# Two modulated mixer blocks: attention, Fourier mixing, gated delta rule, feed-forward

A Trainium2 kernel in raw Bass, and a series of changes to it. Each change is traced through the code, then its result is given.

The kernel walks a list `stream` that holds the weight pieces of the projections: each of these is loaded into a `RAW` buffer, split into a rounded part in `HI` and a remainder in `LO`, and multiplied on PE into one of eight PSUM banks. When a unit's sum is complete, `u.after` starts a generator job that evacuates the bank and does the normalisation, attention, gating or recurrence on AC, DV and GP, with its own matmuls on PE. Jobs take tiles and banks from a `Store` and give them back with tokens, each a counter, a value and an expected time. `Queue.wait` turns a token into a semaphore wait, so tokens alone order the engines, and each engine finally plays its own recorded list. The modulation vectors in `MOD` are built from further items of `stream` (weight pieces of kinds S and M, and F, which finishes a sum of M pieces) that are interleaved with the projections.

## The inputs

The reference program's inputs, by name, type and shape:

~~~text
x: float32 [1, 256, 2048]
c: float32 [1, 2048]
ctx: float32 [1, 256, 2048]
c_ctx: float32 [2048]
w_ada: float32 [1, 2048, 6144]
b_ada: float32 [1, 6144]
norm_g: float32 [1, 2048]
w_in: float32 [1, 2048, 9216]
q_norm_g: float32 [1, 128]
k_norm_g: float32 [1, 128]
w_proj_a: float32 [1, 1536, 2048]
w_proj_b: float32 [1, 512, 2048]
w_out: float32 [1, 2048, 2048]
final_g: float32 [2048]
c_2: float32 [1, 2048]
w_mod_2: float32 [1, 2048, 12288]
b_mod_2: float32 [1, 12288]
norm1_w_2: float32 [1, 2048]
w_in_2: float32 [1, 2048, 18464]
q_norm_w_2: float32 [1, 128]
k_norm_w_2: float32 [1, 128]
conv_w_2: float32 [1, 4, 6144]
a_log_2: float32 [1, 16]
dt_bias_2: float32 [1, 16]
o_norm_w_2: float32 [1, 128]
p_a_2: float32 [1, 2048, 2048]
p_b_2: float32 [1, 2048, 2048]
w_out_2: float32 [1, 2048, 2048]
norm2_w_2: float32 [1, 2048]
w_gate_2: float32 [1, 2048, 5632]
w_up_2: float32 [1, 2048, 5632]
w_down_2: float32 [1, 5632, 2048]
~~~

## The kernel

This version passes the check below. Parts that the changes do not touch are left out, as marked.

~~~python
from collections import deque
from contextlib import ExitStack
import numpy as np
import concourse.bass as bass
from concourse import mybir
ACT = mybir.ActivationFunctionType
ALU = mybir.AluOpType
AX = mybir.AxisListType
F32 = mybir.dt.float32
F32R = mybir.dt.float32r
BF16 = mybir.dt.bfloat16
I32 = mybir.dt.int32
EPS = 1e-6
QS = 128 ** -0.5
NR, NH, NL = 7, 5, 4
HEADS = 5
S_PLACE = (1, 7), (1, 7), (2, 7), (2, 15), (3, 7), (3, 11), (3, 15), (4, 11), (4, 15), (4, 15)
V_LATE, Z_LATE = 1, 1
R_Q, R_GATE, R_OUT, R_MIX, R_PROJ, R_FF = 1.08, 1.08, 1.0, 0.3, 1.0, 1.0
CALLS = 4
MARGIN = 1.2
AHEAD = 3
LOADS = 8
C_C, C_CC, C_C2, C_BADA, C_NG, C_FG, C_BMOD, C_N1, C_N2 = 0, 16, 32, 48, 96, 112, 128, 224, 240
C_QG, C_KG, C_QN, C_KN, C_ON, C_SEL, C_EPS, C_E2, C_CONV = 256, 257, 258, 259, 260, 261, 263, 264, 272
N_COLS = C_CONV + 192
M_SX, M_AX, M_SC, M_AC, M_GATE, M_MOD, M_A1, M_A2, M_ON, M_FG = 0, 1, 2, 3, 4, 5, 11, 12, 13, 14
K_ID, K_ONE, K_CT, K_ST, K_DFT, K_CS = 0, 128, 256, 512, 768, 1792
N_K1 = 2048
K_TRI, K_TRII, K_MASK, K_M1, K_MNEG, K_SBM = 256, 384, 512, 1280, 1536, 1792
N_K2 = 1920
class Count:
    def __init__(self, handle):
        self.handle, self.value = handle, 0
    def add(self, n, when):
        self.value += n
        return [(self, self.value, when)]
def expected(tokens):
    return max((t[2] for t in tokens), default=0.0)
class Queue:
    def __init__(self, done, tail):
        self.ops, self.done, self.seen, self.time, self.tail = [], done, {}, 0.0, tail
    def wait(self, tokens):
        self.time = max(self.time, expected(tokens))
        for count, value, _ in tokens:
            if self.seen.get(count, 0) < value:
                self.seen[count] = value
                self.ops.append((count, value))
# ... lines 49 to 57 left out
    def mark(self):
        return [(self.done, self.done.value, self.time)]
    def play(self, e):
        for op in self.ops:
            if isinstance(op, tuple):
                e.wait_ge(op[0].handle, op[1])
            else:
                op(e)
class Store:
    def __init__(self, items, reserve=0):
        self.free = deque((x, []) for x in items)
        self.reserve = reserve
        self.leaving, self.left = [], []
    def take(self):
        while len(self.free) <= self.reserve:
            yield None
        return self.free.popleft()
    def give(self, item, tokens):
        to = self.left if any(item is x for x in self.leaving) else self.free
        to.append((item, tokens))
    def retire(self, items):
        self.leaving = items
        old, self.free = self.free, deque()
        for x in old:
            self.give(*x)
def block_kernel(nc, src, out):
    es = ExitStack()
    sem = lambda name: Count(es.enter_context(nc.semaphore(name)))
# ... lines 86 to 88 left out
    RAW = [place(f"raw{i}", [128, 1024], F32, at + 4096 * i) for i in range(NR)]
    at += 4096 * NR
    HI = [place(f"whi{i}", [128, 1024], F32R, at + 4096 * i) for i in range(NH)]
    at += 4096 * NH
    LO = [place(f"wlo{i}", [128, 1024], F32R, at + 4096 * i) for i in range(NL)]
    at += 4096 * NL
    a_h = at
    HL = place("act", [128, 2, 2, 16, 256], F32R, at)
    H, L = HL[:, 0, :, :, :], HL[:, 1, :, :, :]
    at += 65536
    a_c = at
    XC = place("xc", [128, 16, 512], F32, a_c)
    KT = place("k_t", [128, 4, 512], F32, a_c)
    V = place("v_tok", [128, 4, 512], F32, a_c + 8192)
    PB = [place(f"prob{i}", [128, 2, 512], F32, a_c + 16384 + 4096 * i) for i in range(2)]
    PTB = [place(f"prob_t{i}", [128, 4, 256], F32, a_c + 24576 + 4096 * i) for i in range(2)]
    MHL = place("m_act", [128, 2, 16, 256], F32R, a_c)
    MH, ML = MHL[:, 0, :, :], MHL[:, 1, :, :]
    XS = place("xs", [128, 16, 256], F32, a_h + 16384)
    TX2 = [place(f"tx2_{i}", [128, 512], F32, a_c + 2048 * i) for i in range(4)]
    TX = [place(f"tx{i}", [128, 256], F32, a_c + 8192 + 1024 * i) for i in range(8)]
    MA = place("merge_a", [128, 16, 256], F32, a_c)
    OB = place("out_b", [128, 16, 256], F32, a_c + 16384)
    HR = place("h_res", [128, 16, 256], F32, a_c + 16384)
    FHL = place("ff_act", [128, 2, 6, 256], F32R, a_c)
    FH, FL = FHL[:, 0, :, :], FHL[:, 1, :, :]
    at += 32768
    ACC = place("acc", [128, 2048], F32, at)
# ... lines 117 to 120 left out
    KB = place("kb", [128, 256], BF16, a_k + 1024 + 4 * (N_K2 - 256))
    at += 8192
    COLS = place("cols", [128, N_COLS], F32, at)
    at += 4 * N_COLS
    MOD = place("mod", [128, 16, 16], F32, at)
    at += 1024
    ONER = place("one_r", [128, 128], F32R, at + 384)
    CS = place("c_split", [128, 16, 4], F32R, at)
    CA = place("c_act", [128, 2, 16], F32, at + 256)
    TRIR = place("tri_r", [128, 128], F32R, at + 384 + 512)
    at += 384 + 1024
    BETA = place("beta", [128, 2, 16], F32, at)
    G = place("g", [128, 2, 16], F32, at + 128)
    GB = place("g_bias", [128, 3, 16], F32, at + 256)
    EA = place("ea", [128, 16], F32, at + 448)
    DTB = place("dtb", [128, 16], F32, at + 512)
    at += 576
    SM = [place(f"small{i}", [128, 8], F32, at + 32 * i) for i in range(32)]
# ... lines 139 to 142 left out
    def rounded(tile):
        return next(r for t, r in zip(T2 + TX2, T2R) if t is tile)
# ... lines 145 to 147 left out
    PS = [es.enter_context(nc.psum_tensor(f"ps{i}", [128, 512], F32)) for i in range(8)]
    spill = src["spill"]
    scratch = src["scratch"]
    PE, AC, DV, GP, SP = (Queue(sem(n), tail) for n, tail in
# ... lines 152 to 164 left out
    def k2(i, n=128):
        return K2[:, i - 256:i - 256 + n]
    def size(x):
        n = 1
        for d in x.shape[1:]:
            n *= d
        return n
# ... lines 172 to 174 left out
    def ln_table():
        if table[0] != "ln":
            table[0] = "ln"
            AC.put(lambda e: e.preload_act_table_set("natural_log_exp_and_others"), [], tell=False, cost=1.28)
    def act(o, i, func, needs, scale=1.0, bias=None, accum=None):
        kw = {"scale": scale}
        load = 0.0
        if func == ACT.Ln:
            ln_table()
        elif func == ACT.Tanh and table[0] != "tanh":
            table[0], load = "tanh", 1.29
        if bias is not None:
            kw["bias"] = bias
        if accum is not None:
            kw["accum_out"] = accum
        cost = load + (0.05 if psum(i) else 0.11) + size(o) / 1210 + 0.09 * (column(scale) + column(bias) + (accum is not None))
        return AC.put(lambda e: e.activation(o, i, func, **kw), needs, cost=cost)
    def copy(o, i, needs, scale=1.0):
        return act(o, i, ACT.Copy, needs, scale=scale)
    def copy_v(o, i, needs):
        return DV.put(lambda e: e.tensor_copy(o, i), needs, cost=0.07 + size(o) * (0.00104 if psum(i) else 0.00052))
    def tt(o, a, b, op, needs, q=None):
        return (q or DV).put(lambda e: e.tensor_tensor(o, a, b, op), needs, cost=max(0.4, size(o) * 0.0036) if q else 0.07 + size(o) * 0.00104)
    def ts(o, a, s1, op0, needs, s2=None, op1=None, q=None):
        cost = 0.4 if q else (0.07 + 0.06 * column(s1) + size(o) * (0.00104 if psum(a) else 0.00052))
        if op1 is None:
            return (q or DV).put(lambda e: e.tensor_scalar(o, a, s1, None, op0), needs, cost=cost)
        return (q or DV).put(lambda e: e.tensor_scalar(o, a, s1, s2, op0, op1), needs, cost=cost)
    def stt(o, a, s, b, op0, op1, needs, accum=None):
        kw = {} if accum is None else {"accum_out": accum}
        return DV.put(lambda e: e.scalar_tensor_tensor(o, a, s, b, op0, op1, **kw), needs,
                      cost=0.07 + size(o) * 0.00104 + 0.06 * column(s))
    def mm(o, w, x, start, stop, needs=(), tell=False):
        cost = 2 * max(0.107, size(o) / 1200) if x.dtype == F32 else size(o) / 2265 + 0.005
        return PE.put(lambda e: e.matmul(o, w, x, start=start, stop=stop), needs, tell, cost)
    def flip(o, i, needs=(), tell=False):
        return PE.put(lambda e: e.transpose(o, i, ident), needs, tell, 0.109)
    def flip_blocks(o, i, needs):
        return DV.put(lambda e: e.transpose(o, i), needs, cost=0.1 + size(o) * 0.00104)
    def dma(o, i, count, needs=(), q=None):
        q = q or SP
        q.wait(needs)
        q.ops.append(lambda e: e.dma_start(o, i).then_inc(count.handle, 16))
        q.time += max(0.65, size(o) * 4 * 128 / 360e3)
        return count.add(16, q.time + 2.0)
    def lo_part(o, full, hi, needs):
        return tt(o, full, hi.bitcast(F32), ALU.subtract, needs)
    def hop(tokens):
        if expected(tokens) > PE.time + 0.05:
            yield [(c, v, when - MARGIN) for c, v, when in tokens]
# ... lines 225 to 241 left out
    def mm_lo(u, w, rhs, last, needs, tell):
        o = u.out if u.width == 512 else u.bank[:, 256:512]
        return mm(o, w, rhs[1], False, last, needs, tell=tell)
# ... lines 245 to 253 left out
    U, W = pair(0), pair(1)
# ... lines 255 to 262 left out
    def rsqrt_apart(y, v, w, needs):
        yield from hop(needs)
        r = yield from rsqrt_from(y, v, w, act(y, v, ACT.Ln, needs))
        return r
    def rsqrt_from(y, v, w, k):
        k = act(y, y, ACT.Exp, k, scale=-0.5)
        j = act(w, y, ACT.Square, k)
        yield j
        j = stt(w, v, -0.5, w, ALU.mult, ALU.mult, j)
        return stt(y, w, 1.5, y, ALU.add, ALU.mult, j + k)
# ... lines 273 to 285 left out
    def rest():
        if not step():
            later = [j[1] for j in jobs if j[1] > PE.time]
            if later:
                PE.time = min(later)
    def start(gen, n=0):
        for _ in range(n):
            next(gen)
        jobs.append([gen, 0.0])
    def result(gen):
        try:
            next(gen)
        except StopIteration as e:
            return e.value
    def settle():
        n = 0
        while jobs:
            rest()
            n += 1
            assert n < 9000, "jobs do not end"
    def grab_bank():
        n = 0
        while not banks.free:
            rest()
            n += 1
            assert n < 900, "no bank"
        return banks.free.popleft()
# ... lines 313 to 315 left out
    class Unit:
        def __init__(self, width, rhs, after, gate=None):
            self.width, self.rhs, self.after, self.gate = width, rhs, after, gate
            self.bank = None
        @property
        def out(self):
            return self.bank[:, :].rearrange("p (s t) -> p s t", s=2)
    def add(item):
        stream.append(item)
    def gemm(name, weights, pieces, rhs, after, width=256, kt0=0, gate=None):
        u = Unit(width, rhs, after, gate)
        k = 0
        n = sum(pieces)
        for p in pieces:
            add({"kind": "G", "src": weights(k, p), "cols": 128 * p, "unit": u,
                 "kts": list(range(k, k + p)), "last": n - 1, "kt0": kt0})
            k += p
        return u
# ... lines 334 to 349 left out
    def prepare(i):
        it = stream[i]
        kind = it["kind"]
        if kind in "GSB":
# ... lines 354 to 359 left out
            t = copy(hi, raw, it["in"] + (pe_free["hi", n - NH] if n >= NH else []))
            u = lo_part(lo, raw, hi, it["in"] + t + (pe_free["lo", n - NL] if n >= NL else []))
            it["hi"], it["lo"] = t, u
            raw_free[it["raw"]] = t + u
        elif kind == "M":
# ... lines 365 to 369 left out
            if kt == 0:
                t = ts(a, raw, w, ALU.mult, it["in"] + state.get(key, []) + state["c_act"])
            else:
                t = stt(a, raw, w, a, ALU.mult, ALU.add, it["in"] + state[key])
            state[key] = t
            raw_free[it["raw"]] = t
        elif kind == "F":
# ... lines 377 to 382 left out
            t = copy(hi[:, :], a, state[key] + pe_free["hi", n - NH])
            u = lo_part(lo[:, :], a, hi[:, :], t + pe_free["lo", n - NL])
            it["hi"], it["lo"] = t, u
            state[key] = t + u
    state = {}
    def piece(it):
# ... lines 389 to 393 left out
        elif kind in "SBF":
            it["pe"](it)
        if kind in "GSBF":
            step()
# ... lines 398 to 406 left out
    def run_gemm(it):
# ... lines 408 to 413 left out
                rest()
                n_ += 1
                assert n_ < 2000, "gate stays shut"
            u.bank, free = grab_bank()
            PE.wait(free)
        PE.wait(it["hi"])
        count = 0
        for j, kt in enumerate(it["kts"]):
            x, needs = ready(u.rhs, it["kt0"] + kt)
            mm_hi(u, hi[:, 128 * j:128 * j + 128], x, kt == 0, needs)
            count += 2
            if count >= CALLS:
                step()
                count = 0
        last = None
        for j, kt in enumerate(it["kts"]):
            x, needs = u.rhs(it["kt0"] + kt)
            w = lo[:, 128 * j:128 * j + 128]
            end = j == len(it["kts"]) - 1
            last = mm_lo(u, w, x, kt == it["last"], it["lo"], end)
            count += 1
            if count >= CALLS and not end:
                step()
                count = 0
        pe_free[("hi", n)] = pe_free[("lo", n)] = last
        if it["kts"][-1] == it["last"]:
            u.after(u.bank, last)
    def together(units, weights, groups=((0, 4), (4, 4), (8, 4), (12, 4))):
        units = [Unit(*u) for u in units]
        out = []
        for k, n in groups:
            m = 2 if n == 4 else 3
            out.append([{"kind": "B", "src": weights(i, m, slice(128 * k, 128 * k + 128 * n)), "shape": m, "cols": 128 * m * n,
                         "pe": run_group, "units": units[i:i + m], "kts": range(k, k + n)} for i in range(0, len(units), m)])
        return out
    def run_group(it):
        n = it["n"]
        hi, lo = HI[n % NH], LO[n % NL]
        last = None
        at = 0
        for u in it["units"]:
            if it["kts"][0] == 0:
                u.bank, free = grab_bank()
                PE.wait(free)
            for kt in it["kts"]:
                x, needs = ready(u.rhs, kt)
                w = slice(at, at + 128)
                mm_hi(u, hi[:, w], x, kt == 0, needs + it["hi"])
                last = mm_lo(u, lo[:, w], x, kt == 15, it["lo"], kt == it["kts"][-1])
                at += 128
            if kt == 15:
                u.after(u.bank, last)
            step()
        pe_free[("hi", n)] = pe_free[("lo", n)] = last
    def flow():
        n = len(stream)
        for i in range(-LOADS, n):
            if 0 <= i + LOADS < n:
                issue(i + LOADS)
            first = i >= 0 and stream[i]["kind"] == "X"
            if first:
# ... lines 475 to 482 left out
    def first_loads():
        state["cols"] = dma(COLS[:, :], src["cols"], l_cols)
    def act_c():
# ... lines 486 to 488 left out
        for i, c in enumerate((C_C, C_CC, C_C2)):
            t = act(big[:, 16 * i:16 * i + 16], col(c, 16), ACT.Tanh, cols, scale=0.5)
            t = stt(big[:, 64 + 16 * i:80 + 16 * i], big[:, 16 * i:16 * i + 16], 1.0, col(c, 16), ALU.add, ALU.mult, t)
            f = big[:, 128 + 16 * i:144 + 16 * i]
            t = ts(f, big[:, 64 + 16 * i:80 + 16 * i], 0.5, ALU.mult, t)
            if i < 2:
                h = CS[:, :, 2 * i]
                a = copy(h, f, t)
                toks += a + lo_part(CS[:, :, 2 * i + 1], f, h, a + t)
            if i != 1:
                j = 0 if i == 0 else 1
                toks += copy(CA[:, j, :], f, t)
        state["c_act"] = toks
        t = tt(MOD[:, M_FG, :], col(C_FG, 16), col(C_FG, 16), ALU.mult, cols)
        ts(MOD[:, M_FG, :], MOD[:, M_FG, :], EPS, ALU.add, t)
        t1.give(big, toks)
    GROUPS = ((0, 2), (2, 2), (4, 4), (8, 4), (12, 4))
    def s_pe(it):
        sec, j, kts = it["sec"], it["j"], it["kts"]
        c = 128 * GROUPS[j][1]
        if kts[0] == 0:
            state["rows", sec], free = grab_bank()
            PE.wait(free)
# ... lines 512 to 516 left out
        for x, w in ((0, HI[n % NH]), (1, LO[n % NL])):
            if x:
                PE.wait(it["lo"])
            for k, kt in enumerate(kts):
                last = mm(b[0:4, 0:c], CS[:, kt, :], w[:, c * k:c * k + c], kt == 0 and x == 0, kt == 15 and x == 1,
                          tell=(kt == kts[-1] and x == 1))
        pe_free[("hi", n)] = pe_free[("lo", n)] = last
        if kts[-1] == 15:
            start(s_cols(j, sec, b, last))
    def s_cols(j, sec, bank, tok):
        k, n = GROUPS[j]
        rows, f = yield from t2.take()
        t = copy(rows[0:4, 0:128 * n], bank[0:4, 0:128 * n], tok + f)
# ... lines 530 to 536 left out
        for s in range(2):
            bias = col(C_BADA + 16 * (1 - sec) + k, n)
            i = bank[:, 0:2 * n].rearrange("p (b s) -> p s b", s=2)[:, s, :]
            slot = (M_AX, M_SX)[sec] + 2 * s
            o = MOD[:, slot, k:k + n]
            t = tt(o, i, bias, ALU.add, last)
            toks += t
            if sec == 0:
# ... lines 545 to 549 left out
    def squares():
        bank, f = yield from banks.take()
        for kt in range(16):
            sq, g = yield from t2.take()
            x = XC[:, kt, :]
            if kt % 2:
                t = tt(sq[:, :], x, x, ALU.mult, state["xc"][kt // 4] + g)
            else:
                t = act(sq[:, :], x, ACT.Square, state["xc"][kt // 4] + g)
            t = mm(bank[:, :], ones, sq[:, :], kt == 0, kt == 15, t + f + state["k1"], tell=True)
            t2.give(sq, t)
        state["squares"] = bank, t
    def norm_in():
        bank, t = state["squares"]
        v, f = yield from t2.take()
        yield t
        t = ts(v[:, :], bank[:, :], 1.0 / 2048, ALU.mult, t + f, EPS, ALU.add)
        banks.give(bank, t)
        y, f = yield from t2.take()
        w, f2 = yield from t2.take()
        r = yield from rsqrt_apart(y[:, :], v[:, :], w[:, :], t + f + f2)
        t2.give(v, r)
        t2.give(w, r)
        state["r_in"] = y, r
        scale_x(0)
    def tiles_of(j):
        return range(GROUPS[j][0], sum(GROUPS[j]))
    def scale_x(j):
        y, r = state["r_in"]
        for kt in tiles_of(j):
            state["xr", kt] = tt(XC[:, kt, :], XC[:, kt, :], y[:, :], ALU.mult, r, q=GP)
        if j == len(GROUPS) - 1:
            t2.give(y, state["xr", 15])
    operand = {}
    def h_group(j):
        while ("xr", GROUPS[j][0]) not in state:
            yield None
        for kt in tiles_of(j):
            toks = []
            for s in range(2):
                u, f = yield from t1.take()
                a, b = MOD[:, M_AX + 2 * s, kt:kt + 1], MOD[:, M_SX + 2 * s, kt:kt + 1]
                x = XC[:, kt, 256 * s:256 * s + 256]
                needs = state["xr", kt] + state["mod", 0, j] + state["mod", 1, j]
                t = ts(u[:, :], x, a, ALU.mult, f + needs, b, ALU.add)
                h = act(H[:, s, kt, :], x, ACT.Identity, needs, scale=a, bias=b)
                l = tt(L[:, s, kt, :], u[:, :], H[:, s, kt, :].bitcast(F32), ALU.subtract, t + h, q=GP)
                t1.give(u, l)
                toks += h + l
            operand["u", kt] = toks
            yield None
        if j < len(GROUPS) - 1:
            scale_x(j + 1)
        else:
            state["xc_read"] = toks
    def halves(x):
        return x, x[:, 0, :], x[:, 1, :]
    def rhs_u(kt):
        return halves(HL[:, :, 0, kt, :]), operand.get(("u", kt))
    def rhs_both(kt):
        return (None, H[:, :, kt, :], L[:, :, kt, :]), operand.get(("u", kt))
    kv_tok = {}
    def swap_halves(o, i, count, needs):
        dma(o[0:64, :], i[64:128, :], count, needs)
        return dma(o[64:128, :], i[0:64, :], count)
    def k_job(kv, bank, tok):
        sq, f = yield from t2.take()
        t = act(sq[:, :], bank[:, :], ACT.Square, tok + f)
        kg, f = yield from t2.take()
        c = copy(kg[:, :], bank[:, :], f + tok, scale=col(C_KG))
        banks.give(bank, c)
        ks, f = yield from t1.take()
        cnt, fc = yield from swaps.take()
        sw = swap_halves(ks[:, 0:256], kg[:, 0:256], cnt, c + f + fc)
        yield c
        bank, f = yield from banks.take()
        t = mm(bank[:, :], ones, sq[:, :], True, True, t + f, tell=True)
        v = ts(sq[:, :], bank[:, :], 1.0 / 128, ALU.mult, t, EPS, ALU.add)
        banks.give(bank, v)
        y, f = yield from t2.take()
# ... lines 630 to 646 left out
        kv_tok["k", kv] = a + d
    def v_job(kv, bank, tok):
        vt, f = yield from t2.take()
        c = copy(vt[:, :], bank[:, :], tok + f)
        banks.give(bank, c)
        yield c
        while "xc_read" not in state:
            yield None
        bank, f = yield from banks.take()
        PE.wait(f)
        for k in range(4):
            t = flip(bank[:, 128 * k:128 * k + 128], vt[:, 128 * k:128 * k + 128], c, tell=k == 3)
        t2.give(vt, t)
        o = copy(V[:, :, 128 * kv:128 * kv + 128], bank[:, :].rearrange("p (k d) -> p k d", k=4), t + state["xc_read"])
        banks.give(bank, o)
        kv_tok["v", kv] = o
# ... lines 663 to 672 left out
    def q_job(h, bank, tok):
# ... lines 674 to 688 left out
        v, y, w, mx, su = sm[:, 0:2], sm[:, 2:4], sm[:, 4:6], sm[:, 4:6], sm[:, 6:8]
        k = ts(v, bank[:, 0:2], 1.0 / 128, ALU.mult, t + f, EPS, ALU.add)
        banks.give(bank, k)
        t1.give(sq, t)
        r = rsqrt_cols(y, v, w, k)
        r = ts(y, y, QS, ALU.mult, r, q=GP)
        yield sw
        a = tt(qg[:, 0:256], qg[:, 0:256], K1[:, K_CT:K_CT + 256], ALU.mult, c + sw)
# ... lines 697 to 705 left out
        for i in range(2):
# ... lines 707 to 711 left out
            yield from hop(m)
            e = act(p[:, i, :], bank[:, :], ACT.Exp, m + fp, scale=y[:, i:i + 1], bias=mx[:, i:i + 1], accum=su[:, i:i + 1])
            banks.give(bank, e)
        t1.give(qg, t)
# ... lines 716 to 718 left out
        for i in range(2):
            n += ts(p[:, i, :], p[:, i, :], v[:, i:i + 1], ALU.mult, k, 0.5, ALU.mult)
        small.give(sm, n)
        yield n
# ... lines 723 to 786 left out
    def tanh_job(key, bank, tok):
        w, a = yield from join(bank, tok)
        yield from hop(a)
        gate_tile[key] = w, act(w[:, :], w[:, :], ACT.Tanh, a, scale=0.5)
# ... lines 791 to 799 left out
    def merge1_a(n):
        def done(w, a):
            gate_tile["ya", n] = w, a
            yield a
        return done
# ... lines 805 to 813 left out
    def rhs_m(kt):
        return halves(MHL[:, :, kt, :]), operand.get(("m", kt))
    def rhs_p(kt):
        return halves(HL[:, :, 1, kt, :]), operand.get(("w", kt))
    def add_scaled(o, bank, g, x, needs):
        t = stt(o, bank[:, 256:512], g, x, ALU.mult, ALU.add, needs)
        return stt(o, bank[:, 0:256], g, o, ALU.mult, ALU.add, t)
# ... lines 821 to 841 left out
    def boundary1():
# ... lines 843 to 856 left out
        t = mm(other[:, m1], ones, sq[:, m1], False, True, tell=True)
        k = act(y[:, m2], bank[:, m2], ACT.Ln, tn + fy, scale=1.0 / 2048, bias=col(C_E2))
        j = ts(v[:, m2], bank[:, m2], 1.0 / 2048, ALU.mult, k + fv, EPS * EPS, ALU.add)
        banks.give(bank, j)
        root = rsqrt_from(y[:, m2], v[:, m2], w[:, m2], k + j + fw)
        next(root)
        k = ts(v[:, m1], other[:, m1], 1.0 / 2048, ALU.mult, t, EPS, ALU.add)
        banks.give(other, k)
        s1, s0 = state["sec", M_MOD + 1], state["sec", M_MOD]
# ... lines 866 to 872 left out
    def u1_job(v, y, w, kv, needs):
        yield from operands(U, "u", XS, M_A1, M_MOD, y[:, 256:512], needs)
        r1 = yield from rsqrt_apart(y[:, 0:256], v[:, 0:256], w[:, 0:256], kv)
        t2.give(v, r1)
        t2.give(w, r1)
        yield from x2_job(y, r1, operand["u", 15])
    def operands(pair, name, x, a, b, r, needs):
        late = None
        for n in range(17):
            if n < 16:
                u, f = yield from t1.take()
                t = stt(u[:, :], x[:, n, :], MOD[:, a, n:n + 1], r, ALU.mult, ALU.mult, needs + f)
                yield from hop(t)
                h = act(pair[0](n), u[:, :], ACT.Identity, t, bias=MOD[:, b, n:n + 1])
            if late:
                n_, u_, h_ = late
                l = stt(pair[1](n_), u_[:, :], MOD[:, b, n_:n_ + 1], pair[0](n_).bitcast(F32), ALU.add, ALU.subtract, h_)
                t1.give(u_, l)
                operand[name, n_] = h_ + l
# ... lines 892 to 902 left out
    def m_sum(it):
# ... lines 904 to 911 left out
        pe_free["hi", n] = pe_free["lo", n] = t
        start(m_keep(it["slot"], 8 * it["half"], it["bias"], b))
    def m_keep(slot, at, bias, b):
        d, f = yield from t2.take()
        for c in range(2):
# ... lines 917 to 926 left out
        o = MOD[:, slot, at:at + 8]
        state["sec", slot] = state.get(("sec", slot), []) + tt(o, o, col(bias + at, 8), ALU.add, done)
    def m_items():
        secs = [(M_GATE, 0, C_BADA + 32, lambda kt, h: src["w_ada"][128 * kt:128 * kt + 128, 4096 + 1024 * h:5120 + 1024 * h])]
        for s in range(6):
            secs.append((M_MOD + s, 1, C_BMOD + 16 * s,
                         lambda kt, h, s=s: src["w_mod"][128 * kt:128 * kt + 128, 2048 * s + 1024 * h:2048 * s + 1024 * h + 1024]))
        for slot, vec, bias, w in secs:
            for kt in range(16):
                for half in range(2):
                    yield {"kind": "M", "src": w(kt, half), "cols": 1024, "vec": vec, "kt": kt, "half": half}
            for half in range(2):
                yield {"kind": "F", "pe": m_sum, "slot": slot, "half": half, "bias": bias}
    m_next = m_items()
    m_credit = [0.0]
    def ms(rate):
        m_credit[0] += rate
        while m_credit[0] >= 1:
            m_credit[0] -= 1
            it = next(m_next, None)
            if it:
                add(it)
    w1 = src["w1"]
    tile1 = lambda n: lambda k, p: w1[n, :, 128 * k:128 * k + 128 * p]
    def load_first():
        state["k1"] = dma(K1[:, 0:256], src["k1"][:, 0:256], l_k1)
        state["xc"] = [dma(XC[:, 4 * i:4 * i + 4, :], src["xc"][:, 4 * i:4 * i + 4, :], l_xc[i]) for i in range(4)]
        state["one_r"] = copy(ONER[:, :], ones, state["k1"])
    def load_k1():
        state["k1"] = dma(K1[:, 256:], src["k1"][:, 256:], l_k1)
    first_loads()
    load_first()
    act_c()
    start(squares())
    settle()
    start(norm_in())
    w_ada = src["w_ada"].rearrange("(k p) n -> p k n", p=128)
    def s_group(j):
        k, n = GROUPS[j]
        c, m = 128 * n, 8 // n
        return [{"kind": "S", "src": w_ada[:, kt:kt + m, off:off + c], "shape": m, "cols": 1024, "pe": s_pe, "sec": sec, "j": j,
                 "kts": range(kt, kt + m)} for sec, off in ((0, 2048 + 128 * k), (1, 128 * k)) for kt in range(0, 16, m)]
    k_group = together([(512, rhs_both, lambda b, t, i=i: start((k_job if i < 4 else v_job)(i % 4, b, t))) for i in range(6)],
                       lambda i, m, w: w1[12 + i:12 + i + m, :, w].rearrange("u p c -> p u c"), GROUPS)
    k_group_pieces = iter([x for g in k_group for x in g])
    for j in range(len(GROUPS)):
        for i, x in enumerate(s_group(j)):
            add(x)
            for g, p in S_PLACE:
                if (g, p) == (j, i):
                    add(next(k_group_pieces))
    add({"kind": "L", "run": load_k1})
    stream.extend(k_group_pieces)
    HALVES = (8, 8)
    for i in range(2):
        gemm(f"v{i}", tile1(18 + i), HALVES, rhs_both, lambda b, t, i=i: start(v_job(2 + i, b, t)), width=512)
        ms(R_Q)
    for h in range(12):
        gemm(f"q{h}", tile1(h), HALVES, rhs_u, lambda b, t, h=h: start(q_job(h, b, t)))
        ms(R_Q)
        gemm(f"za{h}", tile1(20 + h), HALVES, rhs_u, lambda b, t, h=h: start(silu_job(("za", h), b, t)))
        ms(R_Q)
    for g in range(4):
        gemm(f"ub{g}", tile1(32 + g), HALVES, rhs_u, lambda b, t, g=g: start(fourier_job(g, b, t)))
        ms(R_Q)
        gemm(f"zb{g}", tile1(36 + g), HALVES, rhs_u, lambda b, t, g=g: start(silu_job(("zb", g), b, t)))
        ms(R_Q)
    tile_p = lambda n: lambda k, p: src["w_proj"][n, :, 128 * k:128 * k + 128 * p]
    tile_pb = lambda n: lambda k, p: src["w_proj"][n, :, 128 * (12 + k):128 * (12 + k) + 128 * p]
    def gates1(n):
        gemm(f"ga{n}", tile1(40 + n), HALVES, rhs_u, lambda b, t, n=n: start(tanh_job(("ga", n), b, t)))
        ms(R_GATE)
        gemm(f"gb{n}", tile1(56 + n), HALVES, rhs_u, lambda b, t, n=n: start(tanh_job(("gb", n), b, t)))
        ms(R_GATE)
    def projs1(n):
        gemm(f"pa{n}", tile_p(n), (6, 6), rhs_p, lambda b, t, n=n: start(gated_job(("ga", n), b, t, merge1_a(n))))
        ms(R_GATE)
        gemm(f"pb{n}", tile_pb(n), (4,), rhs_p, lambda b, t, n=n: start(gated_job(("gb", n), b, t, merge1_b(n))), kt0=12)
    for n in range(2):
        gates1(n)
    for n in range(16):
        projs1(n)
        if n + 2 < 16:
            gates1(n + 2)
    def reload_x():
        settle()
        v = src["xc"].rearrange("p k (s t) -> p k s t", s=2)
        needs = state["p_last"]
        state["xs_in"] = dma(XS[:, :, :], v[:, :, 0, :], l_misc, needs)
    def last_proj():
        state["p_last"] = PE.mark()
        reload_x()
# ... lines 1019 to 1021 left out
    for n in range(16):
        gemm(f"out{n}", tile_o("w_out")(n), HALVES, rhs_m, lambda b, t, n=n: start(out1_job(n, b, t)))
        if n < 14:
            ms(R_OUT)
    def load_k2():
        needs = state["fourier_done"] + state["attn_done"]
# ... lines 1028 to 1035 left out
    def more_tiles():
        free = PE.mark()
        for x in TX:
            t1.give(x, free)
        for x in TX2:
            t2.give(x, free)
    def sb_q(h, bank, tok):
# ... lines 1043 to 1049 left out
        yield from hop(t)
        v = ts(sq[:, :], b2[:, 0:256], 1.0 / 128, ALU.mult, t, EPS, ALU.add)
        banks.give(b2, v)
        y, f = yield from t1.take()
# ... lines 1054 to 1061 left out
    def sb_k(h, bank, tok):
# ... lines 1063 to 1072 left out
        sm, f = yield from small.take()
        k = ts(sm[:, 0:2], b2[:, 0:2], 1.0 / 128, ALU.mult, t + f, EPS, ALU.add)
        banks.give(b2, k)
        t1.give(sq, t)
        r = rsqrt_cols(sm[:, 2:4], sm[:, 0:2], sm[:, 4:6], k)
        r = ts(sm[:, 2:4], sm[:, 2:4], QS, ALU.mult, r, q=GP)
        gate_tile["kg", h] = kg, c
        gate_tile["rk", h] = sm, r
# ... lines 1081 to 1091 left out
    def sb_main(h):
        keys = [(n, h) for n in ("qn", "kg", "rk", "vt")]
        while any(k not in gate_tile for k in keys):
            yield None
        (qn, tq), (kg, tk), (sm, tr), (vt, tv) = (gate_tile.pop(k) for k in keys)
        yield tq + tk + tr
        bank, f = yield from banks.take()
        idb, neg = KB[:, 0:128], KB[:, 128:256]
        PE.wait(f + tq + tk + state["k2"])
        mm(bank[:, 0:256], kg[:, 0:128], qn[:, :], True, False)
        mm(bank[:, 0:128], idb, neg, False, True)
# ... lines 1103 to 1167 left out
    def ba_job(bank, tok):
# ... lines 1169 to 1181 left out
        b = act(BETA[:, :, :], v[:, :, 0:16], ACT.Tanh, tok, scale=0.5)
        b = ts(BETA[:, :, :], BETA[:, :, :], 0.5, ALU.mult, b, 0.5, ALU.add)
        k = f + b + state["k2"]
        for i in range(2):
# ... lines 1186 to 1188 left out
        a = act(e, e, ACT.Exp, a, scale=-1.0)
        a = act(e, e, ACT.Ln, a, bias=one)
        k = stt(l, x, 0.0, e, ALU.max, ALU.add, a)
        for i in range(2):
# ... lines 1193 to 1211 left out
    def conv_job(h, x, bank, tok):
        if x == 0:
            state["kq", h] = yield from t2.take()
        xp, f = yield from t2.take()
        z = GP.put(lambda e: e.memset(xp[:, 0:4], 0.0), f)
        yield from hop(tok + f)
        c = copy(xp[:, 4:260], bank[:, 0:256], tok + f)
# ... lines 1219 to 1222 left out
        banks.give(bank, c)
        k = ts(y[:, :], xp[:, 4:260], tap(3), ALU.mult, c + f)
        for j in (2, 1, 0):
            yield k
# ... lines 1227 to 1248 left out
    def both(x):
        return x.rearrange("p (a t) -> p a t", a=2)
    def two(x):
        return x.unsqueeze(1).to_broadcast([128, 2, x.shape[1]])
    def picked(x, s, first=0):
        return bass.AP(tensor=x[:, :].tensor, offset=128 * first, ap=[[256, 128], [2 * s, 64 // s], [128 * (1 - 2 * first) + s, 2], [1, s]])
    def inverse(h, l, c):
        cut = lambda v, s: v.rearrange("p (m o s) -> p m o s", o=2, s=s)
        tm, f = yield from t1.take()
        k = tt(both(tm[:, :]), two(l[:, 0:128]), both(k2(K_M1, 256)), ALU.mult, c + f)
        k = tt(both(tm[:, :]), two(ident), both(tm[:, :]), ALU.subtract, k)
        x, f = yield from t1.take()
        xk = flip_blocks(x[:, :], tm[:, :], k + f)
        tk = flip_blocks(tm[:, 0:128], picked(x, 2, 1), xk)
        pm, pk = yield from t1.take()
        for n in range(6):
# ... lines 1265 to 1268 left out
            yield from hop(t + pk)
            pk = tt(pm[:, 0:128], bank[:, 0:128], k2(K_MASK + 128 * n), ALU.mult, t + pk)
            banks.give(bank, pk)
            yield pk + tk
            bank, f = yield from banks.take()
            t = mm(bank[:, 0:128], tm[:, 0:128], pm[:, 0:128], True, True, f + pk + tk, tell=True)
            pk = t
            yield from hop(t)
            xk = tt(picked(x, s), picked(x, s), cut(bank[:, 0:128], s), ALU.subtract, t)
            banks.give(bank, xk)
            if n < 4:
                tk = flip_blocks(tm[:, 0:128], picked(x, 2 * s, 1), xk)
            elif n == 4:
                yield xk
                bank, f = yield from banks.take()
                PE.wait(f + xk)
                flip(bank[:, 0:128], x[:, 128:256])
                t = flip(bank[:, 128:256], x[:, 0:128], tell=True)
                yield from hop(t)
                tk = copy(tm[:, 0:128].rearrange("p (a s) -> p a s", a=2), bank[:, 0:256].rearrange("p (a s) -> p a s", a=4)[:, 0:4:3, :], t)
                banks.give(bank, tk)
        for y in (l, pm):
            t1.give(y, t)
        yield xk
        bank, f = yield from banks.take()
        t = flip(bank[:, 0:128], x[:, 0:128], f + xk, tell=True)
        yield from hop(t)
        tk = copy(tm[:, 0:128], bank[:, 0:128], t)
        banks.give(bank, tk)
        return x, tm, xk + tk
    def gdn_main(h):
        while "gc" not in state:
            yield None
        gcb, fg = yield from t1.take()
        cnt, fc = yield from swaps.take()
        g_in = dma(gcb[:, :], scratch[h:h + 1, :].to_broadcast([128, 256]), cnt, fg + fc + state["gc"])
        yield g_in
        dt, f = yield from t2.take()
        neg, nul = k2(K_MNEG), k2(K_MNEG + 128)
        d = stt(dt[:, 0:128], gcb[:, 0:128], GB[:, 0, h:h + 1], neg, ALU.add, ALU.add, g_in + f + state["gb"])
        d = stt(dt[:, 128:256], gcb[:, 128:256], GB[:, 1, h:h + 1], nul, ALU.add, ALU.add, [])
        d = stt(dt[:, 256:384], gcb[:, 128:256], GB[:, 2, h:h + 1], neg, ALU.add, ALU.add, [])
        swaps.give(cnt, d)
        t1.give(gcb, d)
        yield from hop(d)
        d = act(dt[:, 0:384], dt[:, 0:384], ACT.Exp, d)
        while ("sq", h) not in gate_tile or ("kq", 1, h) not in state:
            yield None
        kq, _ = state.pop(("kq", h))
        sq, tq = gate_tile.pop(("sq", h))
        kin = tq + state["kq", 1, h] + state["kq", 0, h]
        yield kin
        ba, f = yield from banks.take()
        b2, f2 = yield from banks.take()
        PE.wait(f + f2 + kin)
# ... lines 1324 to 1337 left out
        t1.give(sq, k)
        k = ts(v, v, 0.25, ALU.mult, k, EPS, ALU.add)
        r = rsqrt_cols(y, v, w, k)
        rk, rq, fq = s1[:, 4:6], s1[:, 6:8], s1[:, 0:2]
        r = tt(c1, rk, BETA[:, :, h], ALU.mult, r + state["gb"], q=GP)
        r = ts(c1, c1, 0.25, ALU.mult, r, q=GP)
        r2 = tt(c2, c1, rk, ALU.mult, r, q=GP)
        r3 = tt(ik, v[:, 1:2], rk[:, 1:2], ALU.mult, r, q=GP)
        tr = ts(fq, rq, 0.5 * QS, ALU.mult, r3, q=GP)
        sa, f = yield from t2.take()
        sb, f2 = yield from t1.take()
# ... lines 1349 to 1387 left out
        yield from hop(t)
        k = tt(vv[:, 128:256], vv[:, 128:256], bank[:, 0:128], ALU.subtract, t + c)
        banks.give(bank, k)
        yield k
# ... lines 1392 to 1411 left out
        f2c, vc, wc, yc = s2[:, 2:4], s2[:, 4:6], s2[:, 6:8], s1[:, 2:4]
        k = tt(f2c, fq, fq, ALU.mult, a + tr, q=GP)
        k = tt(vc, f2c, so, ALU.mult, k, q=GP)
        k = ts(vc, vc, 1.0 / 128, ALU.mult, k, EPS, ALU.add, q=GP)
        k = rsqrt_cols(yc, vc, wc, k)
        k = tt(yc, yc, fq, ALU.mult, k, q=GP)
        yield from hop(k)
        for i in range(2):
# ... lines 1420 to 1437 left out
    def ob_job():
        for h in range(16):
            while ("ob", h) not in state:
                yield None
            operand["ob", h] = yield from split(h, W, OB[:, h, :], state["ob", h] + state["pa_done"])
            yield operand["ob", h]
# ... lines 1444 to 1471 left out
    def rhs_oa(kt):
        return halves(HL[:, :, 1, kt, :]), operand.get(("oa", kt))
    def rhs_ob(kt):
        return halves(HL[:, :, 1, kt, :]), operand.get(("ob", kt))
    def rhs_m2(kt):
        return halves(HL[:, :, 0, kt, :]), operand.get(("m2", kt))
    def rhs_u2(kt):
        return halves(HL[:, :, 1, kt, :]), operand.get(("u2", kt))
# ... lines 1480 to 1526 left out
    def u2_job(y, needs):
        yield from operands(W, "u2", HR, M_A2, M_MOD + 3, y[:, :], needs)
        t1.give(y, operand["u2", 15])
# ... lines 1530 to 1562 left out
    def enter2():
        load_k2()
        more_tiles()
        state["on"] = ts(MOD[:, M_ON, 0:1], col(C_ON), 0.5, ALU.mult, [])
    add({"kind": "X", "run": boundary1})
    add({"kind": "X", "run": enter2})
    def gate_a(n):
        gemm(f"ga{n}", tile2(112 + n), HALVES, rhs_u, lambda b, t, n=n: start(tanh_job(("ga2", n), b, t)))
        ms(R_PROJ)
    def proj_a(n):
        def after(b, t, n=n):
            start(pa_job(n, b, t))
            if n == 15:
                state["pa_done"] = t
                start(ob_job())
# ... lines 1578 to 1580 left out
        def after(b, t, h=h, x=x):
            start((sb_q, sb_k, sb_v)[x](h, b, t))
            if x == 2:
                start(sb_main(h))
# ... lines 1585 to 1596 left out
        def after(b, t, h=h, x=x):
            start(conv_job(h, x, b, t))
            if x == 0:
                start(gdn_main(h))
# ... lines 1601 to 1619 left out
    def retire_tiles():
        t1.retire(TX)
        t2.retire(TX2)
    add({"kind": "X", "run": retire_tiles})
    LEAD = 5
# ... lines 1625 to 1631 left out
        def after(b, t, n=n):
            start(tanh_job(("gb2", n), b, t))
            if n == 15:
                state["u_done"] = t
        gemm(f"gb{n}", tile2(128 + n), HALVES, rhs_u, after)
        ms(R_PROJ)
    def proj_b(n):
        gemm(f"pb{n}", tile_o("p_b")(n), HALVES, rhs_ob, lambda b, t, n=n: start(pb_job(n, b, t)))
        ms(R_PROJ)
    LEAD = 6
# ... lines 1642 to 1658 left out
        def after(b, t):
            start((up_job if x else lambda half, i, b, t: silu_job(("wg", half, i), b, t))(half, i, b, t))
# ... lines 1661 to 1681 left out
        def _(e):
            PE.play(e)
        @block.scalar
        def _(e):
            AC.play(e)
        @block.vector
        def _(e):
            DV.play(e)
        @block.gpsimd
        def _(e):
            GP.play(e)
        @block.sync
        def _(e):
            SP.play(e)
    es.close()
def _constants():
# ... lines 1698 to 1702 left out
    pos = np.stack([np.repeat(np.arange(4.0), 64), np.tile(np.arange(64.0), 4)])
# ... lines 1704 to 1750 left out
    def put(at, a):
        cols[:, at:at + a.shape[1]] = a
# ... lines 1753 to 1764 left out
def kernel(**inputs):
# ... lines 1766 to 1770 left out
    src = {k: nc.dram_tensor("in_" + k, v.shape, F32, kind="ExternalInput").ap() for k, v in arrays.items()}
    src["spill"] = nc.dram_tensor("spill", (128, 16, 256), F32).ap()
    src["scratch"] = nc.dram_tensor("scratch", (16, 256), F32).ap()
    out = nc.dram_tensor("out_0_dram", (2048, 256), F32, kind="ExternalOutput").ap()
# ... lines 1775 to 1778 left out
~~~

## The check

Each version is built for the chip and then run in the instruction-level simulator with its race detector on. The run must end, and the outputs must be finite and agree with the reference within bounds. A version can fail by a data race (a PSUM bank conflict among them), a semaphore race, a deadlock, NaN or inf, wrong values, a read of memory that it has not written, or a refusal by the build. The simulator fills memory that was never written with NaN and refuses most reads of bytes that still belong to an earlier tile.

## Change 1, to the kernel above

~~~diff
--- before.py
+++ after.py
@@ -577,7 +577,7 @@
     def scale_x(j):
         y, r = state["r_in"]
         for kt in tiles_of(j):
-            state["xr", kt] = tt(XC[:, kt, :], XC[:, kt, :], y[:, :], ALU.mult, r, q=GP)
+            state["xr", kt] = tt(XC[:, kt, :], XC[:, kt, :], y[:, :], ALU.mult, r)
         if j == len(GROUPS) - 1:
             t2.give(y, state["xr", 15])
     operand = {}
~~~

The in-place multiplication of XC by y in scale_x is issued on the DV queue instead of the GP queue. Two things are to be checked: whether every reader of XC[:, kt, :] in h_group waits for the DV token now held in state["xr", kt], and whether y goes back to t2 only under a token that covers all multiplications reading it.

`scale_x` stores one token per tile in `state["xr", kt]`, and without `q` the helper `tt` puts the multiplication on `DV`. In `h_group`, `needs = state["xr", kt] + ...` is handed both to `ts`, which reads `x` on DV, and to `act`, which reads it on AC. `Queue.wait` appends a wait for every value the queue has not yet seen and exempts no counter, its own included. That wait is required: the Trainium skill's VectorE page says that the drain between two Vector instructions does not make a same-engine read-after-write safe. Both readers therefore see the scaled tile.

The tile `y` is read by sixteen multiplications, all on DV. `norm_in` calls `scale_x(0)`, and each `h_group(j)` but the last calls `scale_x(j + 1)` at its end, so tiles 0 to 15 are issued in order. `Count.add` hands out cumulative values, so the value in `state["xr", 15]` lies behind the fifteen earlier ones. `t2.give(y, state["xr", 15])` runs only for the last group, and its token covers every read of `y`.

Verdict: it passes the check.

Result: the version passed the check.

## Change 2, to the kernel above

~~~diff
--- before.py
+++ after.py
@@ -591,9 +591,11 @@
                 a, b = MOD[:, M_AX + 2 * s, kt:kt + 1], MOD[:, M_SX + 2 * s, kt:kt + 1]
                 x = XC[:, kt, 256 * s:256 * s + 256]
                 needs = state["xr", kt] + state["mod", 0, j] + state["mod", 1, j]
-                t = ts(u[:, :], x, a, ALU.mult, f + needs, b, ALU.add)
+                yield from hop(needs)
                 h = act(H[:, s, kt, :], x, ACT.Identity, needs, scale=a, bias=b)
-                l = tt(L[:, s, kt, :], u[:, :], H[:, s, kt, :].bitcast(F32), ALU.subtract, t + h, q=GP)
+                t = act(u[:, :], x, ACT.Identity, f + needs, scale=a, bias=b)
+                yield from hop(t)
+                l = lo_part(L[:, s, kt, :], u[:, :], H[:, s, kt, :], t + h)
                 t1.give(u, l)
                 toks += h + l
             operand["u", kt] = toks
~~~

In h_group, u is now computed by a second Identity activation on AC, L by lo_part on DV, and two hop calls are added. Two things are to be checked: whether state["xc_read"], built from h and l, covers the activation that reads XC into u, and whether u stays owned, from its wait on f to t1.give, across the added yields.

`state["xc_read"] = toks` is set after tile 15, where `toks` holds `h` and `l` of both halves. The token `t` of the activation into `u` is not in the list, but `l` comes from `lo_part(..., t + h)`, so DV subtracts only after AC's counter has reached `t`. Counter values are cumulative, ScalarE's queue is strict FIFO by the Trainium skill's PSUM page, and the groups follow each other because `scale_x(j + 1)` is called at the end of `h_group(j)`. Waiting for the last `l` therefore covers every activation here that reads `XC`, and the `copy` into `V` in `v_job` waits for `state["xc_read"]`.

`t1.take()` pops `u` out of `free`, and only `t1.give(u, l)` returns it. Its writer waits for `f + needs`; its reader is the subtraction whose token `l` goes back with the tile. `hop` yields a token list and touches no `Store`, so `u` stays with this generator. The job asks for no second tile while it holds `u`, so the added yields close no circle.

Verdict: it passes the check.

Result: the version passed the check.

## Change 3, to the kernel above

~~~diff
--- before.py
+++ after.py
@@ -1293,7 +1293,7 @@
         bank, f = yield from banks.take()
         t = flip(bank[:, 0:128], x[:, 0:128], f + xk, tell=True)
         yield from hop(t)
-        tk = copy(tm[:, 0:128], bank[:, 0:128], t)
+        tk = copy(tm[:, 128:256], bank[:, 0:128], t)
         banks.give(bank, tk)
         return x, tm, xk + tk
     def gdn_main(h):
~~~

The last copy in inverse, which evacuates the transposed x from bank, now writes tm[:, 128:256] instead of tm[:, 0:128]. Two things are to be checked: whether the code in gdn_main that uses the returned tm reads the half that this copy writes, and whether every earlier reader of tm[:, 128:256] is finished when the copy runs.

The loop in `inverse` writes `tm[:, 0:128]` through `flip_blocks` for `n < 4` and through a `copy` for `n == 4`. At `n == 5` the subtraction into `picked(x, s)` still changes `x`, and no branch refreshes `tm`. The last `flip` transposes the finished `x[:, 0:128]`, and its evacuation now lands in `tm[:, 128:256]`. `tm` is not given back; it leaves through `return x, tm, xk + tk` to `gdn_main`, which the diff does not touch. The kernel above delivers the finished transpose in columns 0:128. Those columns now keep the transposed pieces from `n == 4`, without the last correction. Columns 128:256 change too, from the difference with `ident` to the transpose, so whichever half is used differs.

`tm[:, 128:256]` is read by `flip_blocks(x[:, :], tm[:, :], k + f)`. The last `flip` waits for a later DV token `xk`, and the copy waits for that flip, so the read is finished and nothing races.

Every column was written, so the numbers stay finite, but the recurrence multiplies by a wrong inverse.

Verdict: it gives wrong values.

Result: the version gave wrong values.

~~~text
output 0 (1, 256, 2048): relative error 1.665e-01 (under 2e-2 is asked for); farthest at (0, 151, 1511): 102.17988586425781 for 40.966407775878906
~~~

## Change 4, on top of change 2

~~~diff
--- before.py
+++ after.py
@@ -1,3 +1,4 @@
+import itertools
 from collections import deque
 from contextlib import ExitStack
 import numpy as np
@@ -14,7 +15,8 @@
 QS = 128 ** -0.5
 NR, NH, NL = 7, 5, 4
 HEADS = 5
-S_PLACE = (1, 7), (1, 7), (2, 7), (2, 15), (3, 7), (3, 11), (3, 15), (4, 11), (4, 15), (4, 15)
+S_PLACE = (1, 3), (1, 5), (1, 7), (2, 7), (2, 11), (2, 15), (3, 3), (3, 7), (3, 11), (3, 15), (4, 3), (4, 7), (4, 15), (4, 15)
+KV_FIRST = 7
 V_LATE, Z_LATE = 1, 1
 R_Q, R_GATE, R_OUT, R_MIX, R_PROJ, R_FF = 1.08, 1.08, 1.0, 0.3, 1.0, 1.0
 CALLS = 4
@@ -438,13 +440,14 @@
         pe_free[("hi", n)] = pe_free[("lo", n)] = last
         if it["kts"][-1] == it["last"]:
             u.after(u.bank, last)
-    def together(units, weights, groups=((0, 4), (4, 4), (8, 4), (12, 4))):
+    def together(units, weights, groups=((0, 4), (4, 4), (8, 4), (12, 4)), parts=None):
         units = [Unit(*u) for u in units]
         out = []
         for k, n in groups:
-            m = 2 if n == 4 else 3
+            counts = parts[n] if parts else [2] * (len(units) // 2)
             out.append([{"kind": "B", "src": weights(i, m, slice(128 * k, 128 * k + 128 * n)), "shape": m, "cols": 128 * m * n,
-                         "pe": run_group, "units": units[i:i + m], "kts": range(k, k + n)} for i in range(0, len(units), m)])
+                         "pe": run_group, "units": units[i:i + m], "kts": range(k, k + n)}
+                        for m, i in zip(counts, itertools.accumulate(counts, initial=0))])
         return out
     def run_group(it):
         n = it["n"]
@@ -577,7 +580,7 @@
     def scale_x(j):
         y, r = state["r_in"]
         for kt in tiles_of(j):
-            state["xr", kt] = tt(XC[:, kt, :], XC[:, kt, :], y[:, :], ALU.mult, r, q=GP)
+            state["xr", kt] = tt(XC[:, kt, :], XC[:, kt, :], y[:, :], ALU.mult, r)
         if j == len(GROUPS) - 1:
             t2.give(y, state["xr", 15])
     operand = {}
@@ -968,8 +971,9 @@
         c, m = 128 * n, 8 // n
         return [{"kind": "S", "src": w_ada[:, kt:kt + m, off:off + c], "shape": m, "cols": 1024, "pe": s_pe, "sec": sec, "j": j,
                  "kts": range(kt, kt + m)} for sec, off in ((0, 2048 + 128 * k), (1, 128 * k)) for kt in range(0, 16, m)]
-    k_group = together([(512, rhs_both, lambda b, t, i=i: start((k_job if i < 4 else v_job)(i % 4, b, t))) for i in range(6)],
-                       lambda i, m, w: w1[12 + i:12 + i + m, :, w].rearrange("u p c -> p u c"), GROUPS)
+    k_group = together([(512, rhs_both, lambda b, t, i=i: start((k_job if i < 4 else v_job)(i % 4, b, t))) for i in range(KV_FIRST)],
+                       lambda i, m, w: w1[12 + i:12 + i + m, :, w].rearrange("u p c -> p u c"), GROUPS,
+                       {2: (3, 1, 3), 4: (2, 2, 1, 2)})
     k_group_pieces = iter([x for g in k_group for x in g])
     for j in range(len(GROUPS)):
         for i, x in enumerate(s_group(j)):
@@ -980,9 +984,9 @@
     add({"kind": "L", "run": load_k1})
     stream.extend(k_group_pieces)
     HALVES = (8, 8)
-    for i in range(2):
-        gemm(f"v{i}", tile1(18 + i), HALVES, rhs_both, lambda b, t, i=i: start(v_job(2 + i, b, t)), width=512)
-        ms(R_Q)
+    for i in range(KV_FIRST, 8):
+        gemm(f"v{i}", tile1(12 + i), HALVES, rhs_both, lambda b, t, i=i: start(v_job(i - 4, b, t)), width=512)
+        ms(2 * R_Q)
     for h in range(12):
         gemm(f"q{h}", tile1(h), HALVES, rhs_u, lambda b, t, h=h: start(q_job(h, b, t)))
         ms(R_Q)
~~~

Seven units instead of six go through together, with piece sizes from parts and a new S_PLACE, and scale_x moves to DV. Two things are to be checked: whether banks can serve s_pe, s_cols and the jobs while seven units hold theirs, and whether the pieces, one-unit ones included, cover each unit and kt once, with i=7 left for the later gemm.

`PS` has eight banks. `run_group` grabs one per unit only where `kts[0] == 0`, so from group 0 to `kt == 15` seven are held and one is left. `s_pe` grabs that one, with `grab_bank` running `rest()` while none is free. `s_cols` first copies the four rows to a `t2` tile and reads rows and columns through the single name `bank`. `k_job` and `v_job` give their bank before they take another. One bank circulates.

`(3, 1, 3)` starts pieces at units 0, 3, 4 and `(2, 2, 1, 2)` at 0, 2, 4, 5; both cover seven units, and `GROUPS` covers kt 0 to 15 once. `S_PLACE` places 3+3+4+4 pieces and the last four follow. `range(KV_FIRST, 8)` leaves `w1[19]` and `v_job(3)`.

That loop has one trip, which touches the `ms` credit. `boundary1` takes `state["sec", M_MOD + 1]`, the third section of `m_items`, so 3 × (32 + 2) = 102 items must precede it. The credit is 2.16 + 1.08 × (24 + 8 + 32 + 16) + 14 = 102.56, so all 102 enter the stream.

Verdict: it passes the check.

Result: the version passed the check.

## Change 5, on top of change 4

~~~diff
--- before.py
+++ after.py
@@ -444,10 +444,9 @@
         units = [Unit(*u) for u in units]
         out = []
         for k, n in groups:
-            counts = parts[n] if parts else [2] * (len(units) // 2)
+            m = 2 if n == 4 else 3
             out.append([{"kind": "B", "src": weights(i, m, slice(128 * k, 128 * k + 128 * n)), "shape": m, "cols": 128 * m * n,
-                         "pe": run_group, "units": units[i:i + m], "kts": range(k, k + n)}
-                        for m, i in zip(counts, itertools.accumulate(counts, initial=0))])
+                         "pe": run_group, "units": units[i:i + m], "kts": range(k, k + n)} for i in range(0, len(units), m)])
         return out
     def run_group(it):
         n = it["n"]
~~~

The function together again cuts its units into steps of two or three, ignoring parts, while k_group still passes seven units. Two things are to be checked: whether the last piece of each group loads within w1 and run_group uses only the columns of its one unit, and whether the pieces per group match the placement in S_PLACE, so each follows its operands.

With seven units, `range(0, len(units), m)` starts pieces at 0, 3, 6 for `n == 2` and at 0, 2, 4, 6 for `n == 4`. The last piece asks for `w1[18:21]` or `w1[18:20]`; `tile1(56 + n)` reaches index 71, so these slabs exist. Its 768 or 1024 columns fit the `[128, 1024]` buffers. `units[i:i + m]` holds unit 6 alone, and `rearrange("u p c -> p u c")` puts slab 18 first. `run_group` loops over `it["units"]` with `at` rising by 128 per kt from 0, so it reads columns 0:256 or 0:512, exactly slab 18. The other slabs of this piece are loaded but not multiplied from it.

The groups have 3, 3, 4, 4 and 4 pieces. `S_PLACE` has three entries for place 1, three for 2, four for 3 and four for 4, and `stream.extend(k_group_pieces)` adds the final four. Pieces of group j below 4 thus stand inside the S items of group j + 1 and those of group 4 behind the last S item, so each comes after all S items whose `state["mod", 0, j]` and `state["mod", 1, j]` feed `h_group(j)`. Every piece follows what makes its operands.

Verdict: it passes the check.

Result: the version passed the check.
